# A change to a kernel

A Trainium2 kernel in raw Bass. Each change is traced through the code before it is run; then its result is given, and at the end why.

## The inputs

From the reference program:

~~~python
D_MODEL = 1024
BATCH = 1
SEQ = 256
DEPTH = 2
CHUNK = 64
N_A_LAYERS = max(1, DEPTH // 2)
N_B_LAYERS = DEPTH - N_A_LAYERS
N_HEADS = 16
HEAD_DIM = D_MODEL // N_HEADS
Q_BLOCK = 128
CONV_K = 31
N_EXPERTS = 16
N_GROUPS = 4
EXPERTS_PER_GROUP = N_EXPERTS // N_GROUPS
TOP_K = 2
D_EXPERT = D_MODEL
MOE_BLOCK = 256
ALPHA = (2.0 * DEPTH) ** 0.25
BETA = (8.0 * DEPTH) ** -0.25
LN_EPS = 1e-5
kernel_name = "yoco_conformer_fox_grouped_moe_deepnorm"
_drawn_inputs = setup_inputs
def setup_inputs(seed: int = 0) -> dict:
    key = jax.random.key(seed)
    ks = jax.random.split(key, 32)
    D, H, F, E = D_MODEL, N_HEADS, D_EXPERT, N_EXPERTS
    f32 = jnp.float32
    def nrm(i, shape, scale):
        return jax.random.normal(ks[i], shape, f32) * scale
    w_kvf = jnp.concatenate([
        nrm(20, (D, D), D ** -0.5),
        nrm(21, (D, D), BETA * D ** -0.5),
        nrm(22, (D, H), 0.1 * D ** -0.5)], axis=1)
    return {
        "x": nrm(0, (BATCH, SEQ, D), 1.0),
        "c": nrm(1, (BATCH, D), 1.0),
        "w_ada": nrm(2, (DEPTH, D, 6 * D), 0.1 * D ** -0.5),
        "b_ada": nrm(3, (DEPTH, 6 * D), 0.01),
        "ln_mix_g": 1.0 + nrm(4, (DEPTH, D), 0.02),
        "ln_mix_b": nrm(5, (DEPTH, D), 0.02),
        "ln_ffn_g": 1.0 + nrm(6, (DEPTH, D), 0.02),
        "ln_ffn_b": nrm(7, (DEPTH, D), 0.02),
        "w_pw1": nrm(8, (N_A_LAYERS, D, 2 * D), D ** -0.5),
        "b_pw1": nrm(9, (N_A_LAYERS, 2 * D), 0.01),
        "w_dw": nrm(10, (N_A_LAYERS, CONV_K, 1, D), CONV_K ** -0.5),
        "b_dw": nrm(11, (N_A_LAYERS, D), 0.01),
        "conv_ln_g": 1.0 + nrm(12, (N_A_LAYERS, D), 0.02),
        "conv_ln_b": nrm(13, (N_A_LAYERS, D), 0.02),
        "w_pw2": nrm(14, (N_A_LAYERS, D, D), BETA * D ** -0.5),
        "b_pw2": nrm(15, (N_A_LAYERS, D), 0.01),
        "w_ada_kv": nrm(16, (D, 2 * D), 0.1 * D ** -0.5),
        "b_ada_kv": nrm(17, (2 * D,), 0.01),
        "w_kvf": w_kvf,
        "b_f": 1.0 + 4.0 * jax.random.uniform(ks[23], (H,), f32),
        "w_q": nrm(24, (N_B_LAYERS, D, D), D ** -0.5),
        "w_o": nrm(25, (N_B_LAYERS, D, D), BETA * D ** -0.5),
        "router_w": nrm(26, (D, E), D ** -0.5),
        "router_b": nrm(27, (E,), 0.01),
        "w_gate": nrm(28, (DEPTH, E, D, F), D ** -0.5),
        "w_up": nrm(29, (DEPTH, E, D, F), D ** -0.5),
        "w_down": nrm(30, (DEPTH, E, F, D), BETA * F ** -0.5),
    }
def setup_inputs(seed=0):
    import zlib
    import numpy as np
    out = dict(_drawn_inputs(seed))
    spreads = {}
    factors = {'b_pw1': 3.617, 'conv_ln_g': 3.615, 'b_ada_kv': 4.046}
    for name, (base, spread) in spreads.items():
        noise = np.random.default_rng([zlib.crc32(name.encode()), seed]).standard_normal(out[name].shape)
        drawn = base * np.exp(spread * noise) if base else spread * noise
        out[name] = __import__('jax').numpy.asarray(drawn.astype(out[name].dtype))
    for name, factor in factors.items():
        out[name] = (out[name] * factor).astype(out[name].dtype)
    return out
~~~

## The kernel

This version passes the check below. Parts that the changes do not touch are left out, as marked.

~~~python
import collections
import math
from contextlib import ExitStack
import concourse.bass as bass
from concourse import mybir
F32 = mybir.dt.float32
I32 = mybir.dt.int32
ALU = mybir.AluOpType
ACT = mybir.ActivationFunctionType
AX = mybir.AxisListType
P = 128
BANK = 512
# ... lines 13 to 18 left out
def trunk_kernel(nc, x, c, w_ada, b_ada, ln_mix_g, ln_mix_b, ln_ffn_g, ln_ffn_b,
# ... lines 20 to 22 left out
    DEPTH, E, D, F = w_gate.shape
# ... lines 24 to 64 left out
    home, earlier, due, opens = [], [], [], {}
# ... lines 66 to 77 left out
        earlier.append(None if i in opens else last_in.get(s))
# ... lines 79 to 82 left out
        if index in BY_VECTOR:
# ... lines 84 to 105 left out
    with ctx:
        def sb(name, shape, dt=F32):
            return ctx.enter_context(nc.sbuf_tensor(name, shape, dt))
        def sem(name):
            return ctx.enter_context(nc.semaphore(name))
# ... lines 111 to 125 left out
        before = sb("before", [P, P])
# ... lines 127 to 217 left out
        PS = ctx.enter_context(nc.psum_tensor("PS", [P, 8, BANK], F32))
# ... lines 219 to 297 left out
        G_built = sem("G_built")
        GW_built = sem("GW_built")
        X_summed = sem("X_summed")
        X_copied = sem("X_copied")
# ... lines 302 to 315 left out
        GWT_copied = sem("GWT_copied")
        down_half = sem("down_half")
        down_done = sem("down_done")
        none_pending = sem("none_pending")
        G_begun = sem("G_begun")
        GW_begun = sem("GW_begun")
        moved_on = sem("moved_on")
# ... lines 323 to 327 left out
        yb_copied = sem("yb_copied")
# ... lines 329 to 388 left out
        def _(sp):
            def load(index, source):
# ... lines 391 to 405 left out
            def load_wide(index, w):
                for j in range(ADA_G):
                    load(index + j, w[j])
            def load_pair(index, w):
                for h in range(2):
                    load(index + h, w[h])
            def load_experts(index, l):
                for e in range(E):
                    for m, w in enumerate((gate_h, up_h, down_h)):
                        for h in range(2):
                            load(index + 6 * e + 2 * m + h, w[l * E + e, h])
# ... lines 417 to 433 left out
        def _(pool):
# ... lines 435 to 501 left out
            def pass_tiles_on(l):
                pool.wait_ge(routed, l + 1)
                for e in range(E):
# ... lines 505 to 508 left out
                    n = pool.snap(n_pool)
# ... lines 510 to 522 left out
        def _(act):
# ... lines 524 to 589 left out
            def moe(l):
# ... lines 591 to 611 left out
                def gated(n, j):
                    act.wait_ge(XT_copied, n + l)
                    act.activation(XT_all[:, bass.ds(j * QUART, QUART)], XT.rearrange("p c s -> p (c s)"), ACT.Copy).then_inc(XT_kept, 1)
                    take_x(n + 1)
                    act.wait_ge(gate_done, n)
                    act.activation(hhT_all[:, bass.ds(j * QUART, QUART)], gate_ps, ACT.Silu).then_inc(sil_ready, 1)
# ... lines 618 to 620 left out
                def result_of(n, j):
                    act.wait_ge(hhT_kept, n + 1)
                    act.wait_ge(yb_copied, n)
# ... lines 624 to 626 left out
                take_x(act.snap(n_act) + 1)
                for e in range(E):
# ... lines 629 to 631 left out
                    if e < E - 1:
                        with act.Fori(0, blocks) as j:
                            hidden_of(act.snap(n_act) + 1, j)
                            act.reg_add(n_act, n_act, 1)
                    else:
                        act.reg_add(u_act, n_act, 0)
                        with act.Fori(0, blocks) as j:
                            gated(act.snap(n_act) + 1, j)
                            act.reg_add(n_act, n_act, 1)
                        with act.Fori(0, blocks) as j:
                            raised(act.snap(u_act) + 1, j)
                            act.reg_add(u_act, u_act, 1)
                    with act.Fori(0, blocks) as j:
                        result_of(act.snap(m_act) + 1, j)
# ... lines 646 to 767 left out
        def _(pe):
# ... lines 769 to 861 left out
                by = (hT_by_act, hT_by_dve)[k // 2 % 2]
                pe.wait_ge(by, 2 * hs_turned[0] - 1 + k // KH)
            def all_h_there():
                h_there(KD - 3)
                h_there(KD - 1)
            def project(index, banks, done, chunk_ready=None, moving=hT, between=None, begun=False):
                for h in range(2):
                    if h == 1 and between is not None:
                        between()
                    for kk in range(KH):
                        k = KH * h + kk
                        if kk % 2 == 0:
                            arrived(index + h, kk // 2)
                        if chunk_ready is not None:
                            pe.wait_ge(chunk_ready, k + 1)
                        for t in range(TT):
                            for q in range(2):
                                last = pe.matmul(PS[:, banks + 2 * t + q, :], moving[:, k, t * P:(t + 1) * P],
                                                 quarter(index + h, kk, KH)[:, q * BANK:(q + 1) * BANK],
                                                 start=(k == 0 and not begun), stop=(k == KD - 1), skip_group_check=True)
                                if k == t == q == 0:
                                    behind(last)
                    if h == 0:
                        last.then_inc(half_free, 1)
                last.then_inc(done, 1)
                owed[0] = 1
            def project_T(index, banks, done, between=()):
                for h in range(2):
                    for kk in range(KH):
                        k = KH * h + kk
                        if kk % 2 == 0:
                            arrived(index + h, kk // 2)
                        for f in range(KD):
                            last = pe.matmul(PS[:, banks + f // 2, (f % 2) * SEQ:(f % 2 + 1) * SEQ],
                                             quarter(index + h, kk, KH)[:, f * P:(f + 1) * P], hT[:, k, :],
                                             start=(k == 0 and f % 2 == 0), stop=(k == KD - 1),
                                             skip_group_check=True)
                            if k == f == 0:
                                behind(last)
                    if h == 0:
                        last.then_inc(half_free, 1)
                        for rows in between:
                            rows()
                last.then_inc(done, 1)
                owed[0] = 1
            def moe(index, l):
                pe.wait_ge(router_in, ROUTER)
                all_h_there()
                for kk in range(2):
                    for q in range(4):
                        last = pe.matmul(PS[32 * q:32 * q + 32, (B_GATE, B_M)[kk], 0:SEQ],
                                         rw[:, 2 * q:2 * q + 2, :].rearrange("p k e -> p (k e)"), hT[:, 2 * q + kk, :],
                                         start=True, stop=True, tile_position=(0, 32 * q), skip_group_check=True)
                    last.then_inc(logits_parted, 1)
                pe.matmul(PS[:, B_UP, 2 * E:(2 + TT) * E].rearrange("p (t e) -> p t e", t=TT), ones[0:1, :],
                          rbias[0:1, :].unsqueeze(1).to_broadcast([1, TT, E]), start=True, stop=False, skip_group_check=True)
                pe.wait_ge(parts_kept, l + 1)
                pe.wait_ge(parts_copied, l + 1)
                for t in range(TT):
                    for kk in range(2):
                        last = pe.matmul(PS[:, B_UP, 2 * E + t * E:2 * E + (t + 1) * E],
                                         parts[:, kk, t * P:(t + 1) * P], lane[:, kk * E:(kk + 1) * E],
                                         start=False, stop=(kk == 1), skip_group_check=True)
                last.then_inc(logits_done, 1)
                def residual():
                    pe.wait_ge(rT_ready, 2 * (l + 1))
                    for t in range(TT):
                        for k in range(KD):
                            for half in range(2):
                                of = slice(64 * half, 64 * half + 64)
                                bank, at = 2 * (k // KH) + half, QUART * t + k % KH
                                pe.matmul(PS[:, bank, at:at + QUART - 3:KH], rT[of, k, t * P:(t + 1) * P], ident[of, of],
                                          start=(t == 0 and k % KH == 0), stop=True, tile_position=(64 * half, 0),
                                          skip_group_check=True)
                if l == 0:
                    ada_load(L_ADAKV, ADA_G - 1, 6)
                pe.wait_ge(sel_ready, l + 1)
                pe.matmul(PS[:, B_M, 0:E], ones[:, :], r_sel[:, 0, :], start=True, stop=False)
                pe.matmul(PS[:, B_M, 0:E], ones[:, :], r_sel[:, 1, :], start=False, stop=True).then_inc(totals_done, 1)
                pe.matmul(PS[:, B_UP, 0:E], before[:, :], r_sel[:, 0, :], start=True, stop=True)
# ... lines 942 to 948 stand in the diff
                                             hs[:, t, q * QUART:(q + 1) * QUART], start=(t == 0),
                                             stop=(t == TT - 1), tile_position=(0, SLOTS * q),
                                             skip_group_check=True)
                            if t == q == 0:
                                behind(last)
                    last.then_inc(X_summed, 1)
                def turn_x(n):
                    pe.wait_ge(X_copied, n + l)
                    for cc in range(NC):
                        last = pe.transpose(XT_ps[:, cc * P:(cc + 1) * P], Xg[:, cc * P:(cc + 1) * P], ident[:, :])
                    last.then_inc(X_turned, 1)
                def strips(load, h, rows, dst, signal):
                    for kk in range(KH):
                        if kk % 2 == 0:
                            arrived(load + h, kk // 2)
                        q, cc = divmod(KH * h + kk, NC)
                        for s in range(STRIPS):
                            last = pe.matmul(dst[SLOTS * s:SLOTS * (s + 1), :], rows[:, cc, SLOTS * q:SLOTS * (q + 1)],
                                             quarter(load + h, kk, KH)[:, QUART * s:QUART * (s + 1)],
                                             start=(h == 0 and kk == 0), stop=(h == 1 and kk == KH - 1),
                                             tile_position=(0, SLOTS * s), skip_group_check=True)
                    last.then_inc(signal, 1)
                def turn_hh(n):
                    pe.wait_ge(hh_ready, n)
                    columns = hh.rearrange("s (p c) -> s c p", c=NC)
                    for cc in range(NC):
                        last = pe.transpose(hhT_ps[:, cc * P:(cc + 1) * P], columns[:, cc, :], ident[:, :])
                    last.then_inc(hh_turned, 1)
                def turn_gw(n):
                    pe.wait_ge(GW_built, n + l)
                    for t in range(TT):
                        last = pe.transpose(GWT_ps[:, t * P:(t + 1) * P],
                                            GW[0][:, t, :, :].rearrange("p r s -> p (r s)"), ident[:, :])
                    last.then_inc(GW_turned, 1)
                def combine(n, closes=False):
                    pe.wait_ge(yb_copied, n)
                    pe.wait_ge(GWT_copied, n)
                    for t in range(TT):
                        for s in range(STRIPS):
                            last = pe.matmul(sums(t, s),
                                      GWT[SLOTS * s:SLOTS * (s + 1), t * P:(t + 1) * P],
                                      yb[SLOTS * s:SLOTS * (s + 1), :], start=False,
                                      stop=(closes and t == TT - 1), tile_position=(SLOTS * s, 0),
                                      skip_group_check=True)
                            if closes and t == TT - 1:
                                last.then_inc(sums_done, 1)
                    if not closes:
                        last.then_inc(combined, 1)
                def hidden_of(n, load):
                    pe.wait_ge(XT_copied, n + l)
                    pe.wait_ge(hhT_kept, n)
                    strips(load, 0, XT, gate_ps, gate_half)
                    strips(load, 1, XT, gate_ps, gate_done)
                    strips(load + 2, 0, XT, up_ps, up_half)
                    strips(load + 2, 1, XT, up_ps, up_done)
# ... lines 1004 to 1015 stand in the diff
                    pe.wait_ge(XU_ready, kept)
                    of_kept = XU.rearrange("p (c s) -> p c s", c=NC)
                    strips(load + 2, 0, of_kept, up_ps, up_half)
                    strips(load + 2, 1, of_kept, up_ps, up_done)
                    pe.wait_ge(hhT_kept, n)
                    pe.wait_ge(sil_ready, every)
                    turn_hh(n)
                def result_of(n, load):
                    turn_gw(n)
                    combine(n)
                    pe.wait_ge(hhT_copied, n)
                    pe.wait_ge(XT_copied, pe.snap(n_pe) + (l + 1))
                    strips(load + 4, 0, hhT, y_ps, down_half)
                    strips(load + 4, 1, hhT, y_ps, down_done)
                pe.wait_ge(routed, l + 1)
                pe.wait_ge(g2_kept, l + 1)
                sum_x(pe.snap(n_pe) + 1)
                turn_x(pe.snap(n_pe) + 1)
                for e in range(E):
                    blocks = pe.value_load(blocks_i[0:1, e:e + 1], min_val=1, max_val=MOST)
                    if e == 1 and l == 0:
                        pe.wait_ge(ada_added, 4)
                        columns(B_UP, ROW_KV, ROW_KV + 1)
                        pe.wait_ge(col_copied, 3)
                    if e < E - 1:
                        with pe.Fori(0, blocks):
                            hidden_of(pe.snap(n_pe) + 1, index + 6 * e)
                            pe.reg_add(n_pe, n_pe, 1)
# ... lines 1044 to 1050 stand in the diff
                            pe.reg_add(u_pe, u_pe, 1)
                            pe.reg_add(k_pe, k_pe, 1)
                    if e == 0:
                        residual()
                    with pe.Fori(0, blocks):
                        result_of(pe.snap(m_pe) + 1, index + 6 * e)
                        pe.reg_add(m_pe, m_pe, 1)
                combine(pe.snap(m_pe) + 1, closes=True)
            n_pe = ctx.enter_context(pe.register("blocks_pe"))
            pe.reg_mov(n_pe, 0)
            u_pe = ctx.enter_context(pe.register("raised_pe"))
            k_pe = ctx.enter_context(pe.register("kept_pe"))
            pe.reg_mov(k_pe, 0)
            m_pe = ctx.enter_context(pe.register("results_pe"))
            pe.reg_mov(m_pe, 0)
            pe.wait_ge(c_acted, 1)
            ada_load(L_ADA0_G0, 0, 4)
            pe.wait_ge(consts, CONSTS)
            pe.wait_ge(x_in, 16 * TT)
            turn_h(lambda t, k: by_chunk(xs[:, t, :])[:, k // KH, k % KH, :])
            for j in range(1, ADA_G):
                if j == ADA_G - 1:
                    pe.wait_ge(colrows_in, COLROWS)
                    for k in range(KD):
                        last = pe.transpose(PS[:, 6, k * 40:k * 40 + NROWS], colrows[0:NROWS, k * P:(k + 1) * P],
                                            ident[0:NROWS, 0:NROWS])
                    last.then_inc(cols_turned, 1)
                ada_load(L_ADA0_G0, j, 4)
            pe.wait_ge(ada_added, 1)
            columns(5, 1, 2)
            for f in range(KD):
                if f == 2:
                    pe.wait_ge(cols_copied, 1)
                    for q in range(4):
                        for s in range(4):
                            of_shift = colv[:, :, s:TAPS:4]
                            last = pe.matmul(PS[32 * s:32 * s + 32, 7, 64 * q:64 * (q + 1)].rearrange("p (k m) -> p k m", k=KD)[:, :, 0:of_shift.shape[2]],
                                             ident[:, 32 * q:32 * q + 32], of_shift, start=True, stop=True,
                                             tile_position=(0, 32 * s), skip_group_check=True)
                    last.then_inc(taps_spread, 1)
                if f == 3:
                    for j in range(4):
                        of_norms = ident[:, :].rearrange("p (q r) -> p q r", q=4)[:, 2:4, NORM_ROW % 32:NORM_ROW % 32 + 8]
                        last = pe.matmul(PS[:, 5, 16 * j:16 * (j + 1)].rearrange("p (h v) -> p h v", h=2), rows[:, j:BANK:4],
                                         of_norms, start=True, stop=True, skip_group_check=True)
                        if j == 0:
                            behind(last)
                    last.then_inc(lncol_done, 1)
                if f >= 4:
                    pe.wait_ge(u_ready, f - 3)
                tile = slot(L_PW1 + f // 2).rearrange("p (k v f) -> p k v f", k=KD, v=2)
                for g in range(2):
                    for k in range(KD):
                        if f % 2 == g == 0 and k % KH == 0:
                            arrived(L_PW1 + f // 2, k // KH)
                        if f == g == 0 and k % 2 == 0:
                            h_there(k)
                        last = pe.matmul(PS[:, f % 4, g * SEQ:(g + 1) * SEQ],
                                         tile[:, k, g, (f % 2) * P:(f % 2 + 1) * P],
                                         hT[:, k, :], start=(k == 0), stop=(k == KD - 1), skip_group_check=True)
                        if g == k == 0:
                            behind(last)
                last.then_inc(u_mm, 1)
                if f % 2 == 1:
                    owed[0] = 1
            pe.wait_ge(taps_copied, 2)
            def shift_u(i):
                f = CONV_PE[i]
                pe.wait_ge(u_ready, f + 1)
                for q in range(4):
                    n = 4 * i + q
                    if n >= 3:
                        pe.wait_ge(shift_copied, n - 2)
                    for s in range(4):
                        last = pe.matmul(PS[32 * s:32 * s + 32, 5 + n % 3, 0:SHIFTED], ident[:, 32 * q:32 * q + 32],
                                         U[:, f, s:s + SHIFTED], start=True, stop=True, tile_position=(0, 32 * s),
                                         skip_group_check=True)
                        if s == 0:
                            behind(last)
                    last.then_inc(u_shifted, 1)
# ... lines 1131 to 1315 left out
        def _(dve):
# ... lines 1317 to 1416 left out
                                             op0=ALU.mult, op1=ALU.mult).then_inc(shift_ready, 1)
                    if of_moe:
                        for t in range(TT):
                            dve.tensor_scalar(hs_chunks(t, 0), sums_chunks(t, 0), mv[:, t, 0:1], rstd[:, t:t + 1],
                                              ALU.subtract, ALU.mult).then_inc(h_ready, 1)
                        return
                    for t in range(TT):
                        dve.tensor_scalar(chunks(hs, t)[:, 0], by_chunk(xs[:, t, :])[:, 0], mv[:, t, 0:1], rstd[:, t:t + 1],
                                          ALU.subtract, ALU.mult).then_inc(h_ready, 1)
                    return
                dve.wait_ge(gain_kept, 1)
                spreads[0] += 1
                offset = spread_banks(4)
                for t in range(TT):
                    link(dve.scalar_tensor_tensor(out=xs[:, t, :].rearrange("p (b n) -> p b n", b=STRIPS),
                                                  in0=PS[:, 0:STRIPS, QUART * t:QUART * (t + 1)], scalar=mv[:, t, 0:1],
                                                  in1=last_gain.rearrange("p (b n) -> p b n", b=STRIPS),
                                                  op0=ALU.subtract, op1=ALU.mult))
                    dve.scalar_tensor_tensor(out=xs[:, t, :], in0=xs[:, t, :], scalar=rstd[:, t:t + 1], in1=offset,
                                             op0=ALU.mult, op1=ALU.add).then_inc(done, 1)
            def wins(result, values, rows, op):
                n = values.shape[-1]
                mine = values.unsqueeze(3).to_broadcast([P, rows, n, n])
                others = values.unsqueeze(2).to_broadcast([P, rows, n, n])
                link(dve.tensor_tensor(r_beats[:, 0:rows], mine, others, ALU.subtract))
                link(dve.tensor_tensor(r_beats[:, 0:rows], r_beats[:, 0:rows],
                                       beaten_by[:, :, :].unsqueeze(1).to_broadcast([P, rows, n, n]), ALU.is_gt))
                link(dve.tensor_reduce(result, r_beats[:, 0:rows], AX.X, op))
            def moe(l):
                dve.memset(GWT, 0.0).then_inc(none_pending, 1)
                if l == 0:
                    dve.memset(yb, 0.0).then_inc(none_pending, 1)
                lg = PS[:, B_UP, 2 * E:2 * E + TT * E].rearrange("p (t e) -> p t e", t=TT)
                dve.wait_ge(router_in, ROUTER)
                dve.wait_ge(logits_parted, 2 * l + 2)
                dve.tensor_copy(parts[:, 1, :], PS[:, B_M, 0:SEQ]).then_inc(parts_copied, 1)
                dve.wait_ge(none_pending, 2 + l)
                if l == 0:
                    dve.sem_inc(yb_copied, 1)
                    dve.sem_inc(GWT_copied, 1)
                    dve.sem_inc(hhT_kept, 1)
                dve.wait_ge(logits_done, l + 1)
                link(dve.tensor_reduce(r_s[:, :], lg, AX.X, ALU.max))
                dve.tensor_tensor(r_p[:, :, :], lg, r_s[:, :].unsqueeze(2).to_broadcast([P, TT, E]),
                                  ALU.subtract).then_inc(lmax_ready, 1)
                dve.wait_ge(lmax_ready, l + 1)
                pg, eg, selg, wg = (tile[:, :, :].rearrange("p t (g i) -> p (t g) i", g=GROUPS)
                                    for tile in (r_p, r_ex, r_sel, r_w))
                wins(r_rk[:, :, :], pg, 2 * GROUPS, ALU.add)
                dve.wait_ge(lexp_ready, l + 1)
                link(dve.scalar_tensor_tensor(out=wg, in0=r_rk[:, :, :], scalar=PER - 1.0, in1=eg, op0=ALU.is_ge, op1=ALU.mult))
                link(dve.tensor_reduce(r_gs[:, :, :].rearrange("p t g -> p (t g)"), wg, AX.X, ALU.add))
                wins(r_gr[:, :, :], r_gs[:, :, :], TT, ALU.min)
                gb = r_gr[:, :, :].rearrange("p t g -> p (t g)").unsqueeze(2).to_broadcast([P, 2 * GROUPS, PER])
                dve.scalar_tensor_tensor(out=selg, in0=r_rk[:, :, :], scalar=PER - 1.0, in1=gb, op0=ALU.is_ge,
                                         op1=ALU.mult).then_inc(sel_ready, 1)
                if l == 0:
                    add_ada(ROW_KV, 6)
                dve.wait_ge(totals_done, l + 1)
                link(dve.tensor_tensor(r_over[:, :, :], PS[:, B_M, 0:E].unsqueeze(2).to_broadcast([P, E, SEQ // SLOTS]),
                                       limits[:, :].unsqueeze(1).to_broadcast([P, E, SEQ // SLOTS]), ALU.is_gt))
                link(dve.tensor_reduce(r_n[:, :], r_over[:, :, :], AX.X, ALU.add))
                dve.tensor_copy(blocks_i[:, :], r_n[0:1, :]).then_inc(counted, 1)
                link(dve.tensor_tensor(r_before[:, :, :], ahead[:, :, :],
                                       r_n[:, :].unsqueeze(1).to_broadcast([P, E, E]), ALU.mult))
                link(dve.tensor_reduce(r_start[:, :], r_before[:, :, :], AX.X, ALU.add))
                dve.wait_ge(pos_done, l + 1)
                dve.wait_ge(sel_ready, l + 1)
                link(dve.scalar_tensor_tensor(out=r_pos[:, :, :],
                                              in0=PS[:, B_UP, 0:TT * E].rearrange("p (t e) -> p t e", t=TT), scalar=1.0,
                                              in1=r_start[:, :].unsqueeze(1).to_broadcast([P, TT, E]),
                                              op0=ALU.add, op1=ALU.add))
                link(dve.tensor_tensor(r_pos[:, :, :], r_pos[:, :, :], r_sel[:, :, :], ALU.mult))
                dve.tensor_reduce(place[0][:, :], r_pos[:, :, :], AX.X, ALU.max).then_inc(counted, 1)
                dve.tensor_reduce(place[1][:, :], r_pos[:, :, :], AX.X, ALU.add).then_inc(counted, 1)
                dve.wait_ge(counted, COUNTED * l + 3)
                dve.tensor_tensor(place[1][:, :], place[1][:, :], place[0][:, :], ALU.subtract).then_inc(counted, 1)
                dve.wait_ge(counted, COUNTED * (l + 1))
                dve.sem_inc(routed, 1)
                def build_G(n):
# ... lines 1497 to 1503 stand in the diff
                    last.then_inc(G_built, 1)
                def build_GW(n):
                    every = slots[:, :].unsqueeze(1).to_broadcast([P, STRIPS, SLOTS])
                    for i in range(2):
                        for t in range(TT):
                            last = dve.tensor_scalar(GW[i][:, t, :, :], every, late[i][:, t:t + 1], share[i][:, t:t + 1],
                                                     ALU.is_equal, ALU.mult)
                    last.then_inc(GW_begun, 1)
                    dve.wait_ge(GW_begun, n + l)
                    dve.tensor_tensor(GW[0], GW[0], GW[1], ALU.add).then_inc(GW_built, 1)
                def take_xT(n):
                    dve.wait_ge(X_turned, n + l)
                    to = XT.rearrange("p c (q s) -> p c q s", q=STRIPS)
                    over = [acol[:, (OF_FFN0, OF_FFN1)[l], i, :].rearrange("p (q c) -> p c q", c=NC).unsqueeze(3).to_broadcast([P, NC, STRIPS, SLOTS])
                            for i in range(2)]
                    dve.tensor_tensor(to, XT_ps.rearrange("p (c q s) -> p c q s", c=NC, q=STRIPS), over[0], ALU.mult).then_inc(XT_begun, 1)
                    dve.wait_ge(XT_begun, n + l)
                    dve.tensor_tensor(to, to, over[1], ALU.add).then_inc(XT_copied, 1)
                def next_block(n):
# ... lines 1523 to 1529 stand in the diff
                    split = lambda tile: tile.rearrange("p (c q s) -> p c q s", c=NC, q=STRIPS)
# ... lines 1531 to 1536 stand in the diff
                    dve.tensor_tensor(XT.rearrange("p c (q s) -> p c q s", q=STRIPS), split(XM), over[1], ALU.add).then_inc(XT_copied, 1)
                def raised(n, j):
                    dve.tensor_copy(XU, XT_all[:, bass.ds(j * QUART, QUART)]).then_inc(XU_ready, 1)
                    dve.wait_ge(sil_ready, n)
                    dve.wait_ge(up_done, n)
                    dve.tensor_tensor(hh, hhT_all[:, bass.ds(j * QUART, QUART)], up_ps, ALU.mult).then_inc(hh_ready, 1)
                def hidden_of(n):
                    next_block(n)
                    dve.wait_ge(up_done, n)
                    dve.wait_ge(sil_ready, n)
                    dve.tensor_tensor(hh, hh, up_ps, ALU.mult).then_inc(hh_ready, 1)
                    take_xT(n + 1)
                def result_of(n):
                    for i in range(2):
                        last = dve.tensor_scalar(late[i][:, :], late[i][:, :], float(SLOTS), None, ALU.subtract)
                    last.then_inc(late_on, 1)
                    dve.wait_ge(GW_turned, n)
                    dve.wait_ge(combined, n)
                    dve.tensor_copy(GWT, GWT_ps).then_inc(GWT_copied, 1)
                    dve.wait_ge(late_on, n)
                    build_GW(n + 1)
                    dve.wait_ge(down_done, n)
                    dve.tensor_tensor(yb, y_ps, g2b, ALU.mult).then_inc(yb_copied, 1)
                build_G(dve.snap(n_dve) + 1)
                link(dve.tensor_tensor(wg, wg, gb, ALU.mult))
                link(dve.tensor_reduce(r_s[:, :], r_w[:, :, :], AX.X, ALU.add))
                link(dve.reciprocal(r_s[:, :], r_s[:, :]))
                link(dve.tensor_tensor(r_wn[:, :, 0:E], r_w[:, :, :], r_s[:, :].unsqueeze(2).to_broadcast([P, TT, E]), ALU.mult))
                dve.tensor_tensor(r_hit[:, :, :], r_pos[:, :, :],
                                  place[0][:, :].unsqueeze(2).to_broadcast([P, TT, E]), ALU.is_equal).then_inc(weighed, 1)
                dve.wait_ge(weighed, WEIGHED * l + 1)
                dve.tensor_tensor(r_hit[:, :, :], r_hit[:, :, :], r_wn[:, :, :], ALU.mult).then_inc(weighed, 1)
                dve.wait_ge(weighed, WEIGHED * l + 2)
                dve.tensor_reduce(share[0][:, :], r_hit[:, :, :], AX.X, ALU.add).then_inc(weighed, 1)
                dve.tensor_tensor(r_wn[:, :, :], r_wn[:, :, :], r_hit[:, :, :], ALU.subtract).then_inc(weighed, 1)
                dve.wait_ge(weighed, WEIGHED * l + 4)
                dve.tensor_reduce(share[1][:, :], r_wn[:, :, :], AX.X, ALU.add).then_inc(weighed, 1)
                for i in range(2):
                    dve.tensor_copy(late[i][:, :], place[i][:, :]).then_inc(weighed, 1)
                dve.wait_ge(weighed, WEIGHED * (l + 1))
                take_xT(dve.snap(n_dve) + 1)
                build_GW(dve.snap(m_dve) + 1)
                for e in range(E):
                    blocks = dve.value_load(blocks_i[0:1, e:e + 1], min_val=1, max_val=MOST)
                    if e < E - 1:
# ... lines 1582 to 1591 stand in the diff
                        with dve.Fori(0, blocks) as j:
                            raised(dve.snap(u_dve) + 1, j)
                            dve.reg_add(u_dve, u_dve, 1)
                    with dve.Fori(0, blocks):
                        result_of(dve.snap(m_dve) + 1)
                        dve.reg_add(m_dve, m_dve, 1)
            n_dve = ctx.enter_context(dve.register("blocks_dve"))
            dve.reg_mov(n_dve, 0)
            u_dve = ctx.enter_context(dve.register("raised_dve"))
            k_dve = ctx.enter_context(dve.register("kept_dve"))
            dve.reg_mov(k_dve, 0)
            m_dve = ctx.enter_context(dve.register("results_dve"))
            dve.reg_mov(m_dve, 0)
            dve.memset(U[:, :, 0:PAD], 0.0)
            link(dve.memset(U[:, :, PAD + SEQ:PAD + SEQ + 1], 0.0))
            dve.memset(taps4[96:P, :, :, FOURS - 1:FOURS], 0.0).then_inc(taps_zeroed, 1)
            dve.wait_ge(consts, CONSTS)
            dve.wait_ge(rows_in, ROWS)
            add_ada(1, 4)
            dve.wait_ge(col_copied, 1)
            copy_hT(mcol[:, 1, 1, :], mcol[:, 1, 0, :])
            dve.wait_ge(cols_copied, 1)
            tap_done = {}
            for step, f, *taps in DVE_STEPS:
                if step == "u":
                    dve.wait_ge(sig_ready, f + 1)
                    dve.scalar_tensor_tensor(out=U[:, f, PAD:PAD + SEQ], in0=PS[:, f % 4, 0:SEQ],
                                             scalar=colv[:, f, ROW_BA:ROW_BA + 1], in1=SG[:, f % 2, :],
                                             op0=ALU.add, op1=ALU.mult).then_inc(u_ready, 1)
                    continue
                first, count = taps
                if step == "two sums":
                    beside = SG[:, 0, :]
                    for j in range(first, first + count):
                        dve.wait_ge(dchain, tap_done[f])
                        chain[0] += 1
                        tap_done[f] = chain[0]
                        dve.scalar_tensor_tensor(out=CV[:, f, :], in0=U[:, f, j:j + SEQ], scalar=colv[:, f, j:j + 1],
                                                 in1=CV[:, f, :], op0=ALU.mult, op1=ALU.add).then_inc(dchain, 1)
                        chain[0] += 1
                        if j == first:
                            dve.tensor_scalar(beside, U[:, f, j + count:j + count + SEQ], colv[:, f, j + count:j + count + 1],
                                              None, ALU.mult).then_inc(dchain, 1)
                        else:
                            dve.wait_ge(dchain, beside_done)
                            dve.scalar_tensor_tensor(out=beside, in0=U[:, f, j + count:j + count + SEQ],
                                                     scalar=colv[:, f, j + count:j + count + 1], in1=beside, op0=ALU.mult,
                                                     op1=ALU.add).then_inc(dchain, 1)
                        beside_done = chain[0]
                    dve.wait_ge(dchain, beside_done)
                    dve.tensor_tensor(CV[:, f, :], CV[:, f, :], beside, ALU.add).then_inc(conv_summed, 1)
                    continue
                first = (first,) if isinstance(first, int) else first
                for i in range(count):
                    for fc, j0 in zip(f, first):
                        j = j0 + i
                        if j == 0:
                            dve.wait_ge(u_ready, fc + 1)
                            ins = dve.tensor_scalar(CV[:, fc, :], U[:, fc, 0:SEQ], colv[:, fc, 0:1],
                                                    colv[:, fc, ROW_BDW:ROW_BDW + 1], ALU.mult, ALU.add)
                        else:
                            dve.wait_ge(dchain, tap_done[fc])
                            ins = dve.scalar_tensor_tensor(out=CV[:, fc, :], in0=U[:, fc, j:j + SEQ],
                                                           scalar=colv[:, fc, j:j + 1], in1=CV[:, fc, :],
                                                           op0=ALU.mult, op1=ALU.add)
                        if j < TAPS - 1:
                            chain[0] += 1
                            tap_done[fc] = chain[0]
                            ins.then_inc(dchain, 1)
                        else:
                            ins.then_inc(conv_summed, 1)
            dve.wait_ge(conv_summed, KD - len(CONV_PE))
            dve.wait_ge(conv_stacked, len(CONV_PE))
            dve.wait_ge(mean_done, 1)
            for k in range(KD):
                dve.scalar_tensor_tensor(out=CV[:, k, :], in0=PS[:, 7, 0:SEQ], scalar=-1.0 / D, in1=CV[:, k, :],
                                         op0=ALU.mult, op1=ALU.add).then_inc(cen_ready, 1)
            dve.wait_ge(cen_ready, KD)
            dve.wait_ge(csd_ready, 1)
            link(dve.reciprocal(crstd, crstd))
# ... lines 1672 to 1740 left out
def kernel(**inputs):
# ... lines 1742 to 1755 left out
    return r.results[0]["out_0_dram"]
~~~

## The check

Each version is built for the chip and then run in the instruction-level simulator with its race detector on. The run must end, and the outputs must be finite and agree with the reference within bounds. A version can fail by a data race, a semaphore race, a deadlock, NaN or inf, wrong values, a read of memory that it has not written, or a refusal by the build. The simulator fills memory that was never written with NaN and refuses most reads of bytes that still belong to an earlier tile.

## Change 1, to the kernel above

~~~diff
--- before.py
+++ after.py
@@ -942,7 +942,7 @@
                 pe.matmul(PS[:, B_UP, E:2 * E], ones[:, :], r_sel[:, 0, :], start=True, stop=False)
                 pe.matmul(PS[:, B_UP, E:2 * E], before[:, :], r_sel[:, 1, :], start=False, stop=True).then_inc(pos_done, 1)
                 def sum_x(n):
-                    pe.wait_ge(G_built, n + l)
+                    pe.wait_ge(G_built, n + 2 * l)
                     for t in range(TT):
                         for q in range(STRIPS):
                             last = pe.matmul(X_ps[SLOTS * q:SLOTS * (q + 1), :], G[:, t, :],
@@ -1004,12 +1004,14 @@
                     sum_x(n + 1)
                     turn_hh(n)
                     turn_x(n + 1)
-                def gated(last, load, before_all):
+                def gated(last, load, before_all, results):
+                    pe.wait_ge(GWT_copied, results + 1)
+                    sum_x(last + 2)
                     pe.wait_ge(XT_copied, last + (l + 1))
                     pe.wait_ge(hhT_kept, before_all + 1)
                     pe.wait_ge(sil_ready, last)
-                    sum_x(last + 2)
                     strips(load, 0, XT, gate_ps, gate_half)
+                    pe.wait_ge(yb_copied, results + 1)
                     turn_x(last + 2)
                     strips(load, 1, XT, gate_ps, gate_done)
                 def raised(n, load, kept, every):
@@ -1044,7 +1046,7 @@
                     else:
                         pe.reg_add(u_pe, n_pe, 0)
                         with pe.Fori(0, blocks):
-                            gated(pe.snap(n_pe), index + 6 * e, pe.snap(u_pe))
+                            gated(pe.snap(n_pe), index + 6 * e, pe.snap(u_pe), pe.snap(m_pe))
                             pe.reg_add(n_pe, n_pe, 1)
                         with pe.Fori(0, blocks):
                             raised(pe.snap(u_pe) + 1, index + 6 * e, pe.snap(k_pe) + 1, pe.snap(n_pe))
@@ -1497,7 +1499,7 @@
                     for t in range(TT):
                         last = dve.tensor_scalar(G[:, t, :], slots[:, :], place[0][:, t:t + 1], None, ALU.is_equal)
                     last.then_inc(G_begun, 1)
-                    dve.wait_ge(G_begun, n + l)
+                    dve.wait_ge(G_begun, n + 2 * l)
                     for t in range(TT):
                         last = dve.scalar_tensor_tensor(out=G[:, t, :], in0=slots[:, :], scalar=place[1][:, t:t + 1],
                                                         in1=G[:, t, :], op0=ALU.is_equal, op1=ALU.add)
@@ -1523,7 +1525,7 @@
                     for i in range(2):
                         last = dve.tensor_scalar(place[i][:, :], place[i][:, :], float(SLOTS), None, ALU.subtract)
                     last.then_inc(moved_on, 1)
-                    dve.wait_ge(moved_on, n)
+                    dve.wait_ge(moved_on, n + l)
                     build_G(n + 1)
                 def take_xT_late(n, kept):
                     dve.wait_ge(X_turned, n + (l + 1))
@@ -1531,6 +1533,7 @@
                     over = [acol[:, (OF_FFN0, OF_FFN1)[l], i, :].rearrange("p (q c) -> p c q", c=NC).unsqueeze(3).to_broadcast([P, NC, STRIPS, SLOTS])
                             for i in range(2)]
                     dve.tensor_tensor(split(XM), split(XT_ps), over[0], ALU.mult).then_inc(XT_begun, 1)
+                    next_block(n + 1)
                     dve.wait_ge(XT_begun, n + (l + 1))
                     dve.wait_ge(XT_kept, kept)
                     dve.wait_ge(gate_done, n)
@@ -1582,10 +1585,11 @@
                         with dve.Fori(0, blocks):
                             hidden_of(dve.snap(n_dve) + 1)
                             dve.reg_add(n_dve, n_dve, 1)
+                        if e == E - 2:
+                            next_block(dve.snap(n_dve) + 1)
                     else:
                         dve.reg_add(u_dve, n_dve, 0)
                         with dve.Fori(0, blocks):
-                            next_block(dve.snap(n_dve) + 1)
                             take_xT_late(dve.snap(n_dve) + 1, dve.snap(k_dve) + 1)
                             dve.reg_add(n_dve, n_dve, 1)
                             dve.reg_add(k_dve, k_dve, 1)
~~~

### Trace

1. The hunks, in order.
 - PE `sum_x`: the `G_built` wait goes from `n + l` to `n + 2 * l`.
 - PE `gated`: new argument `results`. `sum_x(last + 2)` moves to the front behind a `GWT_copied` wait, and a `yb_copied` wait comes before `turn_x`. Touches `X_ps`, `XT_ps`, `G`, `Xg`.
 - PE call: passes `pe.snap(m_pe)`.
 - DVE `build_G`: the `G_begun` wait becomes `n + 2 * l`.
 - DVE `next_block`: the `moved_on` wait becomes `n + l`.
 - DVE `take_xT_late`: calls `next_block(n + 1)` after the `XM` product.
 - DVE loop: one `next_block` after the hidden loop of expert E-2 (14), none at the head of the last expert's trips.

2. Does the `G_built` count fit in layer 0? Let A be the blocks of experts 0..14 and N the blocks of all 16. The opening `build_G(1)` gives 1. `hidden_of(n)` calls `next_block(n)`, hence `build_G(n + 1)`, leaving n+1, so A+1 after expert 14's loop. The new call `next_block(A + 1)` gives A+2. PE's first gated trip has last = A and waits for `G_built` at A+2, which is met. DVE's trip n = A+1 calls `next_block(A + 2)`, giving A+3, and PE's second trip (last = A+1) asks for A+3. The last DVE trip, n = N, gives N+2. PE's last trip, last = N-1, asks for N+1. Layer 0 ends with N+2, one build unused.

3. Layer 1: the opening is `build_G(N + 1)`, the (N+3)th build, and its wait is N+1+2 = N+3, exact. PE's opening `sum_x(N + 1)` waits for N+3. `hidden_of(N+1)` builds number N+4; PE's `sum_x(N + 2)` waits for N+2+2 = N+4. With `n + l`, the stale build would have satisfied the wait, so `2 * l` is required and correct. `G_begun` has one increment per build and the same counts.

4. `moved_on` has one increment per `next_block`. Layer 0: n at `next_block(n)`, A+1 at the new call, n+1 at late trip n, ending at N+1. Layer 1's first call has n = N+1 and is increment N+2 = n + l. Exact. The extra subtraction on `place` spoils nothing: `late` was copied earlier, and the next layer's `tensor_reduce` rewrites both places.

5. Does G hold the right block? After k calls of `next_block`, place is lowered k times, and G holds block k+1. The post-loop call is the (A+1)th, so G holds A+2; `sum_x(last + 2)` with last = A wants A+2. Late trip n makes it n+2, and the following PE trip wants n+2. Right.

6. Can DVE overwrite G while PE reads it? `build_G` has no wait for PE in its printed lines. The post-loop call follows `take_xT(A + 1)`, which waited `X_turned` at A+1+l. PE's `last.then_inc(X_turned, 1)` for A+1 comes after `sum_x(A + 1)`, and the Trainium skill's tensor page states that matmuls complete in program order. In the late trip, `dve.wait_ge(X_turned, n + (l + 1))` precedes `next_block(n + 1)`, so `sum_x(n + 1)` has finished and G(n+1) is free. The same wait implies that PE had passed its `G_built` wait, so the write after the older write is ordered too. The unused final build has no PE wait behind it; before the next layer rebuilds G, its DVE work waits on later DVE increments (`counted`), and that queue is strict FIFO. This closes.

7. DVE formerly finished expert 14's results before building G(A+2), so `G_built` implicitly ordered PE behind those reads. That cover is gone. What does the early `sum_x` now touch? The definitions of `X_ps`, `GWT_ps`, `XT_ps` and `y_ps` are left out. The waits give the pairing: `turn_gw` follows `turn_x`'s `X_copied` wait, while the y strips wait for `XT_copied`, which frees `XT_ps`. This suggests that X shares with GWT and XT with y.

8. `GWT_copied`: one `sem_inc` at the start, then one per result. After M results it is M+1, and `gated` waits for `results + 1` = M+1, where `m_pe` = M. That is exactly the copy of the last `GWT_ps`, so a PE write into that bank cannot meet the DVE read. `yb_copied` likewise reaches M+1 after the last read of `y_ps`, and stands before `turn_x`. Is `strips(load, 0, XT, gate_ps, ...)` between them exposed to the y read? Ordinary `hidden_of` also writes `gate_ps` right after results, behind only `XT_copied(n + l)` and `hhT_kept(n)`. Both can hold before DVE's last yb product, so a shared gate/y bank would already be exposed there. The check passed that program, which argues for separate banks, though the addresses are unseen.

9. Is `X_ps` itself free at the earlier point? `sum_x(last + 2)` overwrites block last+1, and `turn_x(last + 1)` already waited `X_copied` for it on PE, in `hidden_of` or the previous trip. `gate_ps` still waits `sil_ready, last` and `hhT_kept` before its strips. Only `sum_x` went ahead of them.

10. `XT_ps`: `turn_x(last + 2)` must follow DVE's read of the previous turn. Trip two (last = A+1) waits `XT_copied` at A+2+l, incremented by `take_xT_late(A + 1)` after its `XM` product read `XT_ps`. Trip one waits A+1+l, from `take_xT(A + 1)`. Closed. On DVE, `XM` is read only after `XT_begun, n + (l + 1)`, still below the inserted call.

11. `Xg`: ACT's gated trip waits `XT_copied, n + l` before `take_x(n + 1)`, so turn n has been read out. An earlier `X_summed` does not bypass that. The body of `take_x` is left out and unchanged.

12. Deadlock? Entering `gated`, PE waits for DVE's result M. DVE needs `GW_turned`, `combined` and `down_done` for M, all already issued by PE, so both waits end. G_built(A+2) came even earlier. Late trip n then needs X_turned(n+1), which PE gives after ACT's `take_x(n + 1)`; ACT needs XT_copied(n), already given. DVE next needs `XT_kept`, which ACT issues before `take_x`, and `gate_done(n)`, which PE issues after half 1 without waiting for this DVE trip. With one block the loop ends there. With two or more, PE waits for G_built(n+2), given by `next_block(n + 1)` before DVE's `gate_done` wait, and XT_copied(n+1), given after it. No cycle.

13. Operands: no new tensor forms, only additional register expressions in waits and calls. The register supply is not printed, so no finding rests on it.

14. The counts balance across both layers and no printed ordering is lost. The riskiest new access is the early `sum_x` against DVE's read of `GWT_ps`, closed by `pe.wait_ge(GWT_copied, results + 1)`; next is `turn_x` against `y_ps`, closed by the `yb_copied` wait. The remaining doubt lies in unseen bank aliases. A pass is the forecast.

Verdict before the run: it passes the check (chance of passing: 87 in 100).

### Result

The version passed the check. It also gave the right result on a Trainium2 chip.

## Why change 1 passed

A near version failed with a data race:

~~~text
PsumBankConflict: PSUM bank conflict (core 0): PE WRITE(PS) and the earlier DVE READ(PS) both use PSUM bank 7, partitions 0-31, and nothing orders them: the earlier instruction is DVE instruction #656 and engine PE is only synchronized with DVE instructions through #650.
Prior Instruction I-12906 : DVE TensorTensor wait:S[down_done]>=R[DVE_tmp_12891] out=[dt.float32@work_set+3072:[[9216, 128], [1, 256]]] in=[dt.float32@PS_set+3840:[[4096, 128], [1, 256]], dt.float32@work_set+4864:[[9216, 128], [1, 256]]] op=AluOpType.mult  update:S[yb_copied]++1
[cut]
~~~

From that version to this one:

~~~diff
--- before.py
+++ after.py
@@ -1012,4 +1012,5 @@
                     pe.wait_ge(sil_ready, last)
                     strips(load, 0, XT, gate_ps, gate_half)
+                    pe.wait_ge(yb_copied, results + 1)
                     turn_x(last + 2)
                     strips(load, 1, XT, gate_ps, gate_done)
~~~

The easiest place to break is the last expert's first `gated` trip. Previously its `sum_x(last + 2)` waited for a `G_built` that DVE gave only after expert E-2's results. That indirectly placed PE behind DVE's last read of `y_ps`. The change builds that G before the result loop, so the cover is gone.

Two waits replace it. `pe.wait_ge(GWT_copied, results + 1)` stands before `sum_x`, and `pe.wait_ge(yb_copied, results + 1)` before `turn_x(last + 2)`. Each semaphore gets one increment from the initial `sem_inc` and one per result. With `m_pe` = M, the value M+1 therefore means that the last result's read is complete.

The near version lacks only the `yb_copied` wait. Its message names DVE #656, the product that waits on `down_done` and increments `yb_copied`, reading PS at +3840. With 512 columns per bank, that is bank 7, column 256. PE was synchronized only through #650. The PE write is likely a `turn_x` transpose into `XT_ps`: the added wait stands directly before it, after `sum_x` and the first gate strips, and it removes the conflict.

The rule comes from the message: accesses of two engines to one bank and the same partitions must be ordered. The Trainium skill's PSUM page agrees, by bank and quadrant. G stays safe because DVE waits on `X_turned` before each rebuild that follows.

The trace in hindsight. The forecast was right. Steps 7 and 8 decided it: they saw the ordering through `G_built` vanish and closed the `y_ps` read with `yb_copied` at M+1. The recounts of `G_built` (N+2 after layer 0, N+3 at layer 1's opening), `moved_on` (N+1, then N+2) and `XT_copied` (A+1+l, then A+2+l) agree with the code. Step 7's pairing of XT with y was inferred from waits, with the bank definitions left out; the near run makes it likely, and fixes the y read in bank 7. Step 8's separation of gate from y is supported by the pass. The pairing of X with GWT stays unproved: no version with the early `sum_x` and without the `GWT_copied` wait is shown (not run). Step 11 rested on the left-out body of `take_x`.

To carry over. When a producer's build is moved ahead of a result loop, list which PSUM reads its semaphore had indirectly ordered, and check that each early PE write is still ordered, directly or indirectly, behind the last read of its bank, with the count worked out.
